# A change to a kernel

A Trainium2 kernel in raw Bass. Each change is traced through the code before it is run; then its result is given, and at the end why.

## The inputs

From the reference program:

~~~python
D_MODEL = 1024
BATCH = 1
SEQ = 1024
DEPTH = 1
POOL_WIDTH = D_MODEL // 2
POOL_GROUPS = 4
POOL_GROUP_DIM = POOL_WIDTH // POOL_GROUPS
POOL_WINDOWS = (2, 4, 8, 16)
N_HEADS = 8
HEAD_DIM = 64
ATTN_WIDTH = N_HEADS * HEAD_DIM
KV_DIM = HEAD_DIM
IDX_HEADS = 8
IDX_DIM = 64
TOPK_MAX = 256
ROPE_THETA = 500000.0
ROT_DIM = HEAD_DIM // 4
Q_BLOCK = 128
EPS = 1e-6
IN_SIZES = (
    POOL_WIDTH,
    POOL_WIDTH,
    ATTN_WIDTH,
    KV_DIM,
    KV_DIM,
    ATTN_WIDTH,
    IDX_HEADS * IDX_DIM,
    IDX_DIM,
    IDX_HEADS,
    D_MODEL,
    D_MODEL,
)
IN_WIDTH = 2 * POOL_WIDTH + 2 * ATTN_WIDTH + 2 * KV_DIM + IDX_HEADS * IDX_DIM + IDX_DIM + IDX_HEADS + 2 * D_MODEL
kernel_name = "hybrid_pool_dsa_gated_block"
_drawn_inputs = setup_inputs
def setup_inputs(seed: int = 0) -> dict:
    key = jax.random.key(seed)
    ks = jax.random.split(key, 16)
    f32 = jnp.float32
    x = jax.random.normal(ks[0], (BATCH, SEQ, D_MODEL), f32)
    c = jax.random.normal(ks[1], (BATCH, D_MODEL), f32)
    offsets = jax.random.randint(ks[2], (BATCH, 1), 0, 1024, dtype=jnp.int32)
    positions = offsets + jnp.arange(SEQ, dtype=jnp.int32)[None, :]
    w_ada = jax.random.normal(ks[3], (DEPTH, D_MODEL, 3 * D_MODEL), f32) * (0.5 * D_MODEL ** -0.5)
    b_ada = jax.random.normal(ks[4], (DEPTH, 3 * D_MODEL), f32) * 0.02
    norm_gain = 1.0 + 0.02 * jax.random.normal(ks[5], (DEPTH, D_MODEL), f32)
    w_in = jax.random.normal(ks[6], (DEPTH, D_MODEL, IN_WIDTH), f32) * D_MODEL ** -0.5
    w_pool_group = jax.random.normal(ks[7], (DEPTH, POOL_GROUPS, POOL_GROUP_DIM, POOL_GROUP_DIM), f32) * POOL_GROUP_DIM ** -0.5
    pool_scale = 1.0 + 0.02 * jax.random.normal(ks[8], (DEPTH, POOL_WIDTH), f32)
    q_norm_gain = 1.0 + 0.02 * jax.random.normal(ks[9], (DEPTH, HEAD_DIM), f32)
    k_norm_gain = 1.0 + 0.02 * jax.random.normal(ks[10], (DEPTH, HEAD_DIM), f32)
    w_branch_a = jax.random.normal(ks[11], (DEPTH, POOL_WIDTH, D_MODEL), f32) * POOL_WIDTH ** -0.5
    w_branch_b = jax.random.normal(ks[12], (DEPTH, ATTN_WIDTH, D_MODEL), f32) * ATTN_WIDTH ** -0.5
    w_out = jax.random.normal(ks[13], (DEPTH, D_MODEL, D_MODEL), f32) * D_MODEL ** -0.5
    return {"x": x, "c": c, "positions": positions, "w_ada": w_ada, "b_ada": b_ada,
            "norm_gain": norm_gain, "w_in": w_in, "w_pool_group": w_pool_group,
            "pool_scale": pool_scale, "q_norm_gain": q_norm_gain, "k_norm_gain": k_norm_gain,
            "w_branch_a": w_branch_a, "w_branch_b": w_branch_b, "w_out": w_out}
def setup_inputs(seed=0):
    import zlib
    import numpy as np
    out = dict(_drawn_inputs(seed))
    spreads = {}
    factors = {'b_ada': 6.435,
     'norm_gain': 8.0,
     'pool_scale': 8.0,
     'q_norm_gain': 8.0,
     'k_norm_gain': 8.0}
    for name, (base, spread) in spreads.items():
        noise = np.random.default_rng([zlib.crc32(name.encode()), seed]).standard_normal(out[name].shape)
        drawn = base * np.exp(spread * noise) if base else spread * noise
        out[name] = __import__('jax').numpy.asarray(drawn.astype(out[name].dtype))
    for name, factor in factors.items():
        out[name] = (out[name] * factor).astype(out[name].dtype)
    return out
~~~

## The kernel

This version passes the check below. Parts that the changes do not touch are left out, as marked.

~~~python
from contextlib import ExitStack
import numpy as np
import concourse.bass as bass
from concourse import mybir
F32, F32R, BF16, I32, U8 = (mybir.dt.float32, mybir.dt.float32r, mybir.dt.bfloat16, mybir.dt.int32, mybir.dt.uint8)
ACT, ALU, AX = mybir.ActivationFunctionType, mybir.AluOpType, mybir.AxisListType
P = 128
D = 1024
L = 1024
NT = L // P
KD = D // P
HALF = 512
H, HD = 8, 64
ROT = HD // 4
NF = ROT // 2
THETA = 500000.0
TOPK = min(256, L // 4)
FREE_BLOCKS = TOPK // P
NSEL = NT - FREE_BLOCKS
EPS = 1e-6
GROUPS = 4
KA = 512 // P
CW = 256
IDX_SCALE = float(H ** -0.5 * HD ** -0.5)
ATT_SCALE = float(HD ** -0.5)
MAGIC = 12582912.0
TWO_PI = (6.28125, 0.0019340515136718750, 1.2556416e-06)
# ... lines 28 to 31 left out
KR_KI, KR_WI, KR_K, KR_V, KR_W = 0, 64, 72, 136, 200
# ... lines 33 to 38 left out
def hybrid_layer(nc, x, c, positions, w_ada, b_ada, norm_gain, w_in, w_pool_group, pool_scale,
# ... lines 40 to 43 left out
    def cols(src, first, kt=KD):
# ... lines 45 to 65 left out
    for i in range(4):
        add(("wb", i), cols(w_branch_b, CW * i, KA))
# ... lines 68 to 73 stand in the diff
    for n, (ci, _) in enumerate(pieces):
# ... lines 75 to 90 left out
        Q_STEP[H * (b - 1) + 3], Q_STEP[H * (b - 1) + 5] = (b, 0), (b, 1)
# ... lines 92 to 101 stand in the diff
    for i in range(2):
        pp_uses += [("zb", i, t) for t in range(NT)]
# ... lines 104 to 114 left out
    PP_HT = len(pp_uses)
    pp_bank = [n % 2 for n in range(PP_HT)]
# ... lines 117 to 137 left out
    pp_at = {use: n for n, use in enumerate(pp_uses)}
    pp_prev, pp_done, pp_sig = [], [], []
    last_in, na, nv, full = {}, 0, 0, 0
    for n, use in enumerate(pp_uses):
# ... lines 142 to 144 left out
        by_dve = not by_act or use[0] == "yb"
# ... lines 146 to 151 stand in the diff
        name = [k for k, v in name_of.items() if v == ci][0]
# ... lines 153 to 178 left out
    pt_at, pt_done, na, nv = {}, [], 0, 0
    for n, (key, who) in enumerate(pt_uses):
        pt_at[key] = n
# ... lines 182 to 188 left out
    ps_at, ps_done, na, nv = {}, [], 0, 0
    for n, (key, who) in enumerate(ps_uses):
        ps_at[key] = n
        na += who == "a"
        nv += who == "v"
# ... lines 194 to 199 stand in the diff
        def sb(name, shape, dt=F32):
            return alloc(ctx, name, shape, dt)
        def sem(name):
            return ctx.enter_context(nc.semaphore(name))
        ident = sb("ident", [P, P])
        ident_b = sb("ident_b", [P, P], BF16)
        prefix = sb("prefix", [P, L], BF16)
        diag_bias = sb("diag_bias", [P, P], BF16)
        ident_r = sb("ident_r", [P, P], F32R)
        ones = sb("ones", [P, P])
        col = sb("col", [P, 28])
        pos_col = sb("pos_col", [P, NT])
        gains = sb("gains", [P, 2 * HD])
        c_col = sb("c_col", [P, KD])
        c_silu = sb("c_silu", [P, KD])
        shift = sb("shift", [P, 2 * KD])
        gmul = sb("gmul", [P, KD])
        rot_c = sb("rot_c", [P, NT, ROT])
        rot_s = sb("rot_s", [P, NT, ROT])
        ssx, rx, nx = sb("ssx", [P, NT]), sb("rx", [P, NT]), sb("nx", [P, NT])
        ssq, rq, nq = sb("ssq", [P, NT * H]), sb("rq", [P, NT * H]), sb("nq", [P, NT * H])
# ... lines 221 to 233 left out
        w_hi, w_lo = sb("w_hi", [P, 2, KD, CW], F32R), sb("w_lo", [P, 2, KD, CW], F32R)
        def zone(kib, *tenants):
# ... lines 236 to 239 left out
            sb(f"zone_{kib}".replace(".", "_"), [P, int(kib * 256)])
# ... lines 241 to 247 stand in the diff
                q_stk=alloc(s, "q_stk", [P, H, 2 * HD], F32R), qT=alloc(s, "qT", [P, 2, H, P], F32R),
                prob=alloc(s, "prob", [P, 3, L]),
# ... lines 250 to 257 left out
        (h_raw, wg_raw, col_rows, pos_i, pos_f, gain_row, angle, turns, reduced, trig), score, (y_row, prob_3) = zone(
            16.5, tenants_start,
# ... lines 260 to 266 stand in the diff
                kr = alloc(k, "kr", [P, NT, KR_W])
# ... lines 268 to 273 left out
            qi = alloc(s, "qi", [P, NSEL, H * HD])
# ... lines 275 to 312 left out
        (x_in, xT, ada_acc, kv_hi, kv_lo), ta, tc = zone(70.5, tenants_first, tenants_a, tenants_c)
        q_all, qi, kiT, qi_stk, qiT, kr, kst, rel, zb_out, q_sq = ta
# ... lines 315 to 319 left out
        pp = [ctx.enter_context(nc.psum_tensor(f"pp{i}", [P, 512], F32)) for i in range(2)]
        pt = [ctx.enter_context(nc.psum_tensor(f"pt{i}", [P, 512], F32)) for i in range(2)]
        ps = [ctx.enter_context(nc.psum_tensor(f"ps{i}", [P, 1024], F32)) for i in range(2)]
        q_dram = nc.dram_tensor("q_spill", [L, H * HD], F32).ap()
        zb_dram = nc.dram_tensor("zb_spill", [L, H * HD], F32).ap()
        sga_dram = nc.dram_tensor("sga_spill", [D, L], F32).ap()
        sgb_dram = nc.dram_tensor("sgb_spill", [D, L], F32).ap()
# ... lines 327 to 334 stand in the diff
        w_hi_done, w_lo_done = sem("w_hi_done"), sem("w_lo_done")
# ... lines 336 to 344 stand in the diff
        var_ready = sem("var_ready")
# ... lines 346 to 375 left out
        def wait_out(eng, n):
            if OUT_HOME[n] == "pt":
                eng.wait_ge(pt_full, pt_at[("out", n)] + 1)
                return pt[pt_at[("out", n)] % 2]
            if OUT_HOME[n] == "pp":
                eng.wait_ge(pp_full, pp_sig[pp_at[("out", n)]])
# ... lines 382 to 392 stand in the diff
            sp.dma_start(col_rows[0:8, :], norm_gain.rearrange("a (r p) -> (a r) p", p=P)).then_inc(cols_in, 16)
            sp.dma_start(col_rows[8:12, :], pool_scale.rearrange("a (r p) -> (a r) p", p=P)).then_inc(cols_in, 16)
            sp.dma_start(col_rows[12:28, :], b_ada[:, 0:2 * D].rearrange("a (r p) -> (a r) p", p=P)).then_inc(cols_in, 16)
            sp.dma_start(pos_i[:], positions.rearrange("a (r p) -> (a r) p", p=P)).then_inc(cols_in, 16)
            sp.dma_start(gain_row[:, 0:HD], q_norm_gain).then_inc(rows_in, 16)
            sp.dma_start(gain_row[:, HD:2 * HD], k_norm_gain).then_inc(rows_in, 16)
            ada = w_ada.rearrange("(p k) n -> p k n", k=KD)
            def load_piece(n):
                ci, p = pieces[n]
                if n >= RAW:
                    sp.wait_ge(w_lo_done, n - RAW + 1)
                for src, first, width, to in chunks[ci][1]:
                    view = src.rearrange("(k p) n -> p k n", p=P)
                    sp.dma_start(w_raw[:, n % RAW, :, to:to + width],
# ... lines 407 to 426 stand in the diff
                m, f = UNITS[u]
                r = (2 * i + m) * P
                if n >= 4:
                    sp.wait_ge(ma_out[n % 4], 16 * (n // 4))
# ... lines 431 to 450 left out
            def load_z(b):
                if b >= 2:
                    sp.wait_ge(y_done, 2 * (b - 1))
                sp.dma_start(z_row[:, b % 2, :], zb_dram[b * P:(b + 1) * P, :]).then_inc(z_in[b % 2], 16)
            def load_x_row(n):
                i, t = n // NT, n % NT
                if n >= 4:
# ... lines 458 to 464 stand in the diff
                load_sga(n)
            load_piece(nxt)
            sp.wait_ge(pp_full, PP_HT)
            sp.wait_ge(q_spilled, 16 * NT)
# ... lines 469 to 520 left out
        def split_home(n):
            ci, p = pieces[n]
            width = sum(w for _, _, w, _ in chunks[ci][1])
            if ci == name_of["kv"]:
                return kv_hi[:, 4 * p:4 * p + 4, :], kv_lo[:, 4 * p:4 * p + 4, :], w_raw[:, n % RAW, :, 0:width]
            return (w_hi[:, slot(ci), 4 * p:4 * p + 4, 0:width], w_lo[:, slot(ci), 4 * p:4 * p + 4, 0:width],
                    w_raw[:, n % RAW, :, 0:width])
        def split_piece_hi(act, n):
            hi, _, raw = split_home(n)
            act.wait_ge(raw_in[n % RAW], raw_ready[n])
            nc.scalar.activation(hi, raw, ACT.Copy).then_inc(w_hi_done, 1)
        def split_piece_lo(pool, n):
            hi, lo, raw = split_home(n)
            pool.wait_ge(w_hi_done, n + 1)
            nc.gpsimd.tensor_tensor(lo, raw, hi.bitcast(F32), ALU.subtract).then_inc(w_lo_done, 1)
# ... lines 536 to 551 left out
        MERGE_AFTER = {HEADS + 5: 0, HEADS + 6: 1}
# ... lines 553 to 559 stand in the diff
        @block.tensor
        def _(pe):
            def pp_claim(use):
                n = pp_at[use]
                if pp_prev[n] is not None:
                    wait_done(pe, pp_done[pp_prev[n]], pp_free_a, pp_free_v)
                return pp[pp_bank[n]]
# ... lines 567 to 571 left out
            def ps_claim(key):
                n = ps_at[key]
                if n >= 2:
                    wait_done(pe, ps_done[n - 2], ps_free_a, ps_free_v)
                return ps[n % 2]
            def product(o, a_hi, a_lo, b_hi, b_lo, first, last):
                nc.tensor.matmul(o, a_hi, b_hi, start=first, stop=False)
                nc.tensor.matmul(o, a_hi, b_lo, start=False, stop=False)
# ... lines 580 to 588 stand in the diff
                o = pp_claim(use)
                s, tok, ch = slot(ci), slice(f * HALF, (f + 1) * HALF), slice(m * P, (m + 1) * P)
# ... lines 591 to 593 left out
                last.then_inc(pp_full, 1)
            def yb_transposes(b):
                pe.wait_ge(y_done, 2 * b + 2)
                o = pt_claim(("yb", b)) if b >= YB_PT else pp_claim(("yb", b))
# ... lines 598 to 604 stand in the diff
            nc.tensor.transpose(o[:, 32:32 + NT], pos_f[:], ident[0:NT, 0:NT]).then_inc(pt_full, 1)
            pe.wait_ge(rows_in, 32)
            o = pt_claim("gains")
            nc.tensor.matmul(o[:, 0:2 * HD], ones[0:1, :], gain_row[:], start=True, stop=True).then_inc(pt_full, 1)
# ... lines 609 to 662 stand in the diff
                for k in range(KD):
                    if first and k % 4 == 0:
# ... lines 665 to 677 stand in the diff
# ... lines 678 to 707 left out
                rows_tile("qi", i, t)
# ... lines 709 to 890 left out
            for i in range(4):
                ci = name_of[("wo", i)]
                pe.wait_ge(w_lo_done, pieces_through[ci])
                for t in range(NT):
# ... lines 895 to 898 left out
                    tok = slice(t * P, (t + 1) * P)
# ... lines 900 to 904 left out
        def _(act):
            for t in range(NT // 2):
                act.dma_start(x_in[:, t, :], x[t * P:(t + 1) * P, :]).then_inc(x_tile_in[t], 16)
            act.wait_ge(consts, 1)
# ... lines 909 to 914 stand in the diff
            def square(t):
                act.wait_ge(x_tile_in[t], 16)
                junk_x = (h_raw if t >= NT // 2 else xT)[:, 0:2, :].rearrange("p a q -> p (a q)")
                nc.scalar.activation(junk_x, x_in[:, t, :], ACT.Square, accum_out=ssx[:, t:t + 1]).then_inc(ssx_done, 1)
                act.drain()
            def sqrt_half(f):
# ... lines 921 to 955 stand in the diff
            def pooled_round(g):
                act.wait_ge(ua_used, g + 1)
                nc.scalar.activation(yT_hi[:, g, :], win[:, 0, :], ACT.Copy).then_inc(pooled_hi, 1)
            def yb_hi(b):
                o = pt_take(("yb", b)) if b >= YB_PT else pp_take(("yb", b))
# ... lines 961 to 992 stand in the diff
            def q_tile(i, t):
                o = pp_take(("q", i, t))
                nc.scalar.activation(q_all[:, t, i * CW:(i + 1) * CW], o[:, 0:CW], ACT.Copy).then_inc(pp_free_a, 1)
# ... lines 996 to 1228 left out
        def _(pool):
# ... lines 1230 to 1243 left out
            gp.affine_select(out=diag_bias[:], in_=diag_bias[:], compare_op=ALU.is_ge, fill=NEG_BIAS, base=0,
                             pattern=[[-1, P]], channel_multiplier=1)
# ... lines 1246 to 1259 stand in the diff
            gp.tensor_tensor(wg_lo[:], wg_raw[:], wg_hi[:].bitcast(F32), ALU.subtract).then_inc(wg_lo_done, 1)
# ... lines 1261 to 1273 left out
            def ya_rest(n):
                g, f = n // 2, n % 2
                tok = slice(f * HALF, (f + 1) * HALF)
                pool.wait_ge(ya_hi, n + 1)
                nc.gpsimd.tensor_tensor(yT_lo[:, g, tok], z_silu[:, g % 2, tok], yT_hi[:, g, tok].bitcast(F32),
                                        ALU.subtract).then_inc(ya_lo, 1)
# ... lines 1280 to 1286 stand in the diff
                    qi_split_lo(FREE_BLOCKS)
# ... lines 1288 to 1294 left out
            def causal_scores(b):
                pool.wait_ge(block_scored, b - FREE_BLOCKS + 1)
                own = slice(score_at(b) + b * P, score_at(b) + (b + 1) * P)
# ... lines 1298 to 1430 left out
        def _(dve):
            v = nc.vector
            for k in range(31):
                v.memset(bit_i[:, k:k + 1], 1 << (30 - k))
# ... lines 1435 to 1552 stand in the diff
            v.tensor_copy(rot_c[:, :, NF:ROT], cos)
            v.tensor_scalar(rot_s[:, :, 0:NF], sin, -1.0, None, ALU.mult)
            v.tensor_copy(rot_s[:, :, NF:ROT], sin)
# ... lines 1556 to 1562 stand in the diff
            tmp_b = score[:, NT * ROT:2 * NT * ROT].rearrange("p (t r) -> p t r", r=ROT)
# ... lines 1564 to 1719 left out
                    dve.sem_inc(pt_free_v if OUT_HOME[n] == "pt" else pp_free_v, 1)
# ... lines 1721 to 1803 left out
~~~

## The check

Each version is built for the chip and then run in the instruction-level simulator with its race detector on. The run must end, and the outputs must be finite and agree with the reference within bounds. A version can fail by a data race, a semaphore race, a deadlock, NaN or inf, wrong values, a read of memory that it has not written, or a refusal by the build. The simulator fills memory that was never written with NaN and refuses most reads of bytes that still belong to an earlier tile.

## Change 1, to the kernel above

~~~diff
--- before.py
+++ after.py
@@ -68,6 +68,7 @@
     for i in range(4):
         add(("wo", i), cols(w_out, CW * i))
     pieces = [(ci, p) for ci, (kt, _) in enumerate(chunks) for p in range(kt // 4)]
+    pieces[3], pieces[4] = pieces[4], pieces[3]
     pieces_through = [sum(k // 4 for k, _ in chunks[:ci + 1]) for ci in range(len(chunks))]
     RAW = 3
     raw_ready, got = [], [0] * RAW
@@ -92,10 +93,9 @@
     assert all(i >= max(H * b + 15, max(WA_STEP) + 1) for i, b in YB_STEP.items())
     assert len(YB_STEP) == NT and max(WA_STEP) < min(YB_STEP)
     pp_uses = []
-    EARLY = [(0, 2), (0, 3), (1, 2), (1, 3)]
+    EARLY = [2, 3]
     LATE = [(0, 4), (0, 5), (0, 6), (0, 7), (1, 4), (1, 5), (1, 6), (1, 7)]
-    pp_uses += [("kv", 0, 0), ("kv", 0, 1)] + [("qi", i, t) for i, t in EARLY]
-    pp_uses += [("kv", 0, 4), ("kv", 0, 5)] + [("qi", i, t) for i, t in LATE]
+    pp_uses += [("qi2", t) for t in EARLY] + [("qi", i, t) for i, t in LATE]
     Q_ORDER = [(0, 0), (0, 1), (1, 0), (1, 1)] + [(i, t) for t in range(2, NT) for i in range(2)]
     Q_FIRST = 4
     pp_uses += [("q", i, t) for i, t in Q_ORDER]
@@ -146,6 +146,8 @@
         na, nv, full = na + by_act, nv + by_dve, full + (use[0] != "pv")
         pp_done.append((na if by_act else 0, nv if by_dve else 0))
         pp_sig.append(full)
+    def qi_last(t):
+        return ("qi2", t) if t in EARLY else ("qi", 1, t)
     def slot(ci):
         return (ci - 1) % 2
     def chunk_done(ci):
@@ -194,6 +196,8 @@
         ps_done.append((na if who == "a" else 0, nv if who == "v" else 0))
     def ps_value(key):
         return ps_at[key] + 1
+    PAIRS = KD // 2
+    PE_ROWS = [[0, 1, 4, 5, 6], [0, 4, 5, 6], [4, 5], [4, 5]]
     with ExitStack() as ctx:
         def alloc(stack, name, shape, dt=F32):
             return stack.enter_context(nc.sbuf_tensor(name, shape, dt))
@@ -241,7 +245,7 @@
             return got
         ada_w, (hT_hi, hT_lo), att, (mT_hi, mT_lo) = zone(
             64,
-            lambda s: alloc(s, "ada_w", [P, KD, 2 * D]),
+            lambda s: (alloc(s, "ada_w0", [P, KD, L]), alloc(s, "ada_w1", [P, KD, L])),
             lambda s: (alloc(s, "hT_hi", [P, KD, L], F32R), alloc(s, "hT_lo", [P, KD, L], F32R)),
             lambda s: dict(
                 q_row=alloc(s, "q_row", [P, H * HD]), z_row=alloc(s, "z_row", [P, 2, H * HD]),
@@ -260,7 +264,7 @@
             lambda s: alloc(s, "score", [P, score_at(NT)]),
             lambda s: (alloc(s, "y_row", [P, Y_ROWS, H * HD]), alloc(s, "prob_3", [P, L])))
         def tenants_first(s):
-            return (alloc(s, "x_in", [P, NT, D]), alloc(s, "xT", [P, KD, HALF]), alloc(s, "ada_acc", [P, 2 * D]),
+            return (alloc(s, "x_in", [P, NT, D]), alloc(s, "xT", [P, KD, HALF]), alloc(s, "ada_acc", [P, 2, HALF]),
                     alloc(s, "kv_hi", [P, KD, KR_W], F32R), alloc(s, "kv_lo", [P, KD, KR_W], F32R))
         def tenants_a(s):
             with ExitStack() as k:
@@ -327,8 +331,7 @@
         ma_dram = nc.dram_tensor("ma_spill", [D, L], F32).ap()
         c_in, cols_in, rows_in, group_in = sem("c_in"), sem("cols_in"), sem("rows_in"), sem("group_in")
         x_tile_in = [sem(f"x_tile_in{t}") for t in range(NT)]
-        ada_in = [sem(f"ada_in{k}") for k in range(KD)]
-        ada_end = [sem(f"ada_end{i}") for i in range(4)]
+        ada_in = [[sem(f"ada_in{p}_{r}") for r in range(2)] for p in range(PAIRS)]
         raw_in = [sem(f"raw_in{i}") for i in range(RAW)]
         consts = sem("consts")
         dve_ready = sem("dve_ready")
@@ -336,9 +339,10 @@
         pp_full, pp_free_a, pp_free_v = sem("pp_full"), sem("pp_free_a"), sem("pp_free_v")
         pt_full, pt_free_a, pt_free_v = sem("pt_full"), sem("pt_free_a"), sem("pt_free_v")
         ps_full, ps_free_a, ps_free_v = sem("ps_full"), sem("ps_free_a"), sem("ps_free_v")
-        ada_sum = sem("ada_sum")
+        ada_sum, ada_used_p = sem("ada_sum"), sem("ada_used_p")
+        mod_full, mod_read, gmul_ready = sem("mod_full"), sem("mod_read"), sem("gmul_ready")
         c_silu_done, ssx_done, sqrt_done, trig_done = sem("c_silu_done"), sem("ssx_done"), sem("sqrt_done"), sem("trig_done")
-        xn_done, h_raw_done = sem("xn_done"), sem("h_raw_done")
+        xn_a, xn_v, h_raw_done = sem("xn_a"), sem("xn_v"), sem("h_raw_done")
         hT_hi_done, hT_lo_v, hT_lo_p = sem("hT_hi_done"), sem("hT_lo_v"), sem("hT_lo_p")
         wg_hi_done, wg_lo_done = sem("wg_hi_done"), sem("wg_lo_done")
         qi_roped, kst_ready = sem("qi_roped"), sem("kst_ready")
@@ -382,11 +386,10 @@
                 return pp[0]
             eng.wait_ge(out_full, n + 1)
             return ps[0][:, HALF:2 * HALF]
-        V_POS, V_COL, V_SIN = 1, 2, 3
-        V_MEAN, V_RSQRT = {0: 4, 1: 6}, {0: 5, 1: 7}
-        ADA_COLS = 2 * D // P
-        ADA_PE = 1
-        PARTS = ADA_PE + 1
+        V_POS, V_SIN = 1, 6
+        V_MEAN, V_RSQRT = {0: 2, 1: 4}, {0: 3, 1: 5}
+        def ada_rows(p):
+            return ada_w[p % 2][:, :, HALF:2 * HALF]
         @block.sync
         def _(sp):
             sp.dma_start(c_col[:], c.rearrange("a (p k) -> p (a k)", k=KD)).then_inc(c_in, 16)
@@ -407,20 +410,26 @@
                                  view[:, 4 * p:4 * p + 4, first:first + width]).then_inc(raw_in[n % RAW], 16)
             def load_x(t):
                 sp.dma_start(x_in[:, t, :], x[t * P:(t + 1) * P, :]).then_inc(x_tile_in[t], 16)
+            def load_ada(p):
+                if p >= 2:
+                    sp.wait_ge(ada_sum, p - 1)
+                    sp.wait_ge(ada_used_p, p - 1)
+                for r in range(2):
+                    for part in range(2):
+                        sp.dma_start(ada_rows(p)[:, 4 * r:4 * r + 4, part * CW:(part + 1) * CW],
+                                     ada[:, 4 * r:4 * r + 4, part * D + p * CW:part * D + (p + 1) * CW]).then_inc(ada_in[p][r], 16)
             load_piece(0)
             load_piece(1)
-            for k in range(KD - 1):
-                sp.dma_start(ada_w[:, k, :], ada[:, k, 0:2 * D]).then_inc(ada_in[k], 16)
-            for i in range(4):
-                ch = slice(i * HALF, (i + 1) * HALF)
-                sp.dma_start(ada_w[:, KD - 1, ch], ada[:, KD - 1, ch]).then_inc(ada_end[i], 16)
             load_piece(2)
-            load_x(4)
-            load_x(5)
+            load_ada(0)
             load_piece(3)
-            load_x(6)
-            load_x(7)
+            load_ada(1)
             load_piece(4)
+            load_ada(2)
+            load_piece(5)
+            load_ada(3)
+            for t in range(NT // 2, NT):
+                load_x(t)
             sp.dma_start(wg_raw[:], w_group.rearrange("g c d -> c g d")).then_inc(group_in, 16)
             def load_sga(n):
                 i, u = n // 4, n % 4
@@ -458,7 +467,7 @@
                     sp.wait_ge(o_row_done, n - 3)
                 sp.dma_start(x_row[:, n % 4, :], x[t * P:(t + 1) * P, i * CW:(i + 1) * CW]).then_inc(x_row_in[n % 4], 16)
             first_wa = pieces_through[name_of[("wa", 0)] - 1]
-            for n in range(5, first_wa + 4):
+            for n in range(6, first_wa + 4):
                 load_piece(n)
             nxt = first_wa + 4
             for n in range(3):
@@ -553,7 +562,6 @@
         assert sum(WB_AFTER.values()) == 3 * KA
         Q_STEPS = 2
         assert Q_STEPS * NSEL * H == (2 * NT - Q_FIRST) * KD
-        SPLIT_BY_V = 4
         NORM_IN = range(FREE_BLOCKS, FREE_BLOCKS + 4)
         NORM_TILE = {b: b - FREE_BLOCKS for b in NORM_IN}
         NORM_LATE = range(len(NORM_IN), NT)
@@ -580,9 +588,6 @@
                 return nc.tensor.matmul(o, a_lo, b_hi, start=False, stop=last)
             def rows_step(o, t, ci, k, width):
                 s, tok = slot(ci), slice(t * P, (t + 1) * P)
-                if ci == name_of["kv"]:
-                    return product(o[:, 0:KR_W], hT_hi[:, k, tok], hT_lo[:, k, tok], kv_hi[:, k, :], kv_lo[:, k, :],
-                                   k == 0, k == KD - 1)
                 return product(o[:, 0:width], hT_hi[:, k, tok], hT_lo[:, k, tok],
                                w_hi[:, s, k, 0:width], w_lo[:, s, k, 0:width], k == 0, k == KD - 1)
             def channels(use, ci, m, f, act_hi, act_lo, kt):
@@ -598,7 +603,11 @@
                 for j in range(4):
                     last = nc.tensor.transpose(o[:, j * P:(j + 1) * P], y_row[:, b % Y_ROWS, j * P:(j + 1) * P], ident[:])
                 last.then_inc(pt_full if b >= YB_PT else pp_full, 1)
+            def keep_warm(n):
+                for _ in range(n):
+                    nc.tensor.matmul(pp[1][:], ident_b[:], prefix[:, 0:512], start=True, stop=True)
             pe.wait_ge(consts, 1)
+            keep_warm(8)
             pe.wait_ge(dve_ready, V_POS)
             o = pt_claim("cols")
             nc.tensor.transpose(o[:, 0:28], col_rows[:], ident[0:28, 0:28])
@@ -609,54 +618,54 @@
             def h_transposes(n):
                 f, k = n // KD, n % KD
                 if k == 0:
-                    pe.wait_ge(xn_done, NT // 2 * (f + 1))
+                    pe.wait_ge(xn_a, NT // 4 * (f + 1))
+                    pe.wait_ge(xn_v, NT // 4 * (f + 1))
                 o = pt_claim(("h", n))
                 for j in range(4):
                     last = nc.tensor.transpose(o[:, j * P:(j + 1) * P], x_in[:, 4 * f + j, k * P:(k + 1) * P], ident[:])
                 last.then_inc(pt_full, 1)
             modulation = ps_claim("ada")
-            def keep_warm(n):
-                for _ in range(n):
-                    nc.tensor.matmul(pp[1][:], ident_b[:], prefix[:, 0:512], start=True, stop=True)
-            def ada_columns(k, first, end):
-                for j in range(first, end):
-                    nc.tensor.matmul(modulation[:, k * ADA_COLS + j:k * ADA_COLS + j + 1], ada_w[:, k, j * P:(j + 1) * P],
-                                     c_silu[:, k:k + 1], start=True, stop=True)
-            pe.wait_ge(c_silu_done, 1)
-            pe.wait_ge(ada_in[0], 16)
-            ada_columns(0, 0, ADA_COLS)
-            for n in range(KD):
-                h_transposes(n)
-            keep_warm(12)
-            for i in range(4):
-                pe.wait_ge(ada_sum, i + 1)
-                for j in range(4 * i, 4 * i + 4):
-                    last = nc.tensor.matmul(modulation[:, ADA_PE * ADA_COLS + j:ADA_PE * ADA_COLS + j + 1],
-                                            ada_acc[:, j * P:(j + 1) * P], ones[:, 0:1], start=True, stop=True)
-            last.then_inc(ps_full, 1)
-            keep_warm(4)
-            def kv_half(f):
-                ci = name_of["kv"]
-                o = [pp_claim(("kv", 0, 4 * f)), pp_claim(("kv", 0, 4 * f + 1))]
-                both = ps_claim(("kv2", f))
-                o += [both[:, 0:HALF], both[:, HALF:2 * HALF]]
-                for k in range(KD):
-                    if f == 0 and k % 4 == 0:
-                        pe.wait_ge(w_lo_done, k // 4 + 1)
-                    if f == 1 and k + 2 < KD:
-                        h_transposes(KD + k + 2)
-                    pe.wait_ge(hT_hi_done, KD * f + k + 1)
-                    if f == 0:
-                        pe.wait_ge(hT_lo_v, k + 1)
-                    elif k % 2 == 0:
-                        pe.wait_ge(hT_lo_v, KD + k // 2 + 1)
-                    else:
-                        pe.wait_ge(hT_lo_p, (k + 1) // 2)
+            def mod_column(p, j):
+                at = HALF * (p % 2) + j
+                return modulation[:, at:at + 1]
+            def ada_columns(p):
+                if p >= 2:
+                    pe.wait_ge(mod_read, p - 1)
+                for r in PE_ROWS[p]:
+                    pe.wait_ge(ada_in[p][r // 4], 32)
                     for j in range(4):
-                        last = rows_step(o[j], 4 * f + j, ci, k, KR_W)
-                        if k == KD - 1 and j < 2:
-                            last.then_inc(pp_full, 1)
-                last.then_inc(ps_full, 1)
+                        last = nc.tensor.matmul(mod_column(p, j), ada_rows(p)[:, r, j * P:(j + 1) * P], c_silu[:, r:r + 1],
+                                                start=(r == PE_ROWS[p][0] and j == 0), stop=False)
+                last.then_inc(ada_used_p, 1)
+            def ada_total(p):
+                pe.wait_ge(ada_sum, p + 1)
+                for j in range(4):
+                    last = nc.tensor.matmul(mod_column(p, j), ada_acc[:, p % 2, j * P:(j + 1) * P], ones[:, 0:1],
+                                            start=False, stop=(j == 3))
+                last.then_inc(mod_full, 1)
+            def kv_step(o, f, k):
+                pe.wait_ge(hT_hi_done, KD * f + k + 1)
+                if f == 0:
+                    pe.wait_ge(hT_lo_p, k + 1)
+                elif k % 2 == 0:
+                    pe.wait_ge(hT_lo_v, k // 2 + 1)
+                else:
+                    pe.wait_ge(hT_lo_p, KD + (k + 1) // 2)
+                for j in range(4):
+                    tok = slice((4 * f + j) * P, (4 * f + j + 1) * P)
+                    last = product(o[:, j * CW:j * CW + KR_W], hT_hi[:, k, tok], hT_lo[:, k, tok], kv_hi[:, k, :],
+                                   kv_lo[:, k, :], k == 0 and j % 2 == 0, k == KD - 1 and j % 2 == 1)
+                if k == KD - 1:
+                    last.then_inc(ps_full, 1)
+            def early_step(k):
+                pe.wait_ge(w_lo_done, 4 if k < 4 else 6)
+                for t in EARLY:
+                    o = pp_claim(("qi2", t)) if k == 0 else pp[pp_bank[pp_at[("qi2", t)]]]
+                    tok = slice(t * P, (t + 1) * P)
+                    last = product(o[:], hT_hi[:, k, tok], hT_lo[:, k, tok], w_hi[:, :, k, :], w_lo[:, :, k, :],
+                                   k == 0, k == KD - 1)
+                    if k == KD - 1:
+                        last.then_inc(pp_full, 1)
             def rows_tile(kind, i, t, first=False):
                 ci = name_of[(kind, i)]
                 o = pp_claim((kind, i, t))
@@ -665,13 +674,28 @@
                         pe.wait_ge(w_lo_done, pieces_through[ci - 1] + k // 4 + 1)
                     last = rows_step(o, t, ci, k, CW)
                 last.then_inc(pp_full, 1)
-            kv_half(0)
-            for i, t in EARLY:
-                rows_tile("qi", i, t, first=t == 2)
-                if (i, t) == (1, 2):
-                    h_transposes(KD)
-                    h_transposes(KD + 1)
-            kv_half(1)
+            pe.wait_ge(c_silu_done, 1)
+            ada_columns(0)
+            h_transposes(0)
+            h_transposes(1)
+            ada_total(0)
+            both = ps_claim(("kv2", 0))
+            for p in range(PAIRS):
+                pe.wait_ge(w_lo_done, 1 if p < PAIRS // 2 else 2)
+                kv_step(both, 0, 2 * p)
+                kv_step(both, 0, 2 * p + 1)
+                h_transposes(2 * p + 2)
+                h_transposes(2 * p + 3)
+                if p + 1 < PAIRS:
+                    ada_columns(p + 1)
+                    ada_total(p + 1)
+                early_step(2 * p)
+                early_step(2 * p + 1)
+            both = ps_claim(("kv2", 1))
+            for k in range(KD):
+                if k + 2 < KD:
+                    h_transposes(KD + k + 2)
+                kv_step(both, 1, k)
             def key_transposes(kind, s, f):
                 pe.wait_ge(kst_ready, 1 if kind == "ki" else 2)
                 o = pt_claim((kind, s, f))
@@ -909,6 +933,7 @@
             nc.scalar.activation(ident_r[:], ident[:], ACT.Copy)
             act.wait_ge(c_in, 16)
             nc.scalar.activation(c_silu[:], c_col[:], ACT.Silu).then_inc(c_silu_done, 1)
+            nc.scalar.activation(nq[:, 0:1], ones[:, 0:1], ACT.Sqrt)
             def pt_take(key):
                 act.wait_ge(pt_full, pt_at[key] + 1)
                 return pt[pt_at[key] % 2]
@@ -921,35 +946,37 @@
                 act.wait_ge(dve_ready, V_MEAN[f])
                 nc.scalar.activation(rx[:, 4 * f:4 * f + 4], ssx[:, 4 * f:4 * f + 4], ACT.Sqrt).then_inc(sqrt_done, 1)
             def scale(t):
-                nc.scalar.activation(x_in[:, t, :], x_in[:, t, :], ACT.Copy, scale=rx[:, t:t + 1]).then_inc(xn_done, 1)
+                nc.scalar.activation(x_in[:, t, :], x_in[:, t, :], ACT.Copy, scale=rx[:, t:t + 1]).then_inc(xn_a, 1)
             square(0)
             square(1)
+            sqrt_half(0)
             split_piece_hi(act, 0)
-            square(2)
             split_piece_hi(act, 1)
-            square(3)
-            act.wait_ge(dve_ready, V_SIN)
-            nc.scalar.activation(trig[:], reduced[:], ACT.Sin).then_inc(trig_done, 1)
-            sqrt_half(0)
             act.wait_ge(dve_ready, V_RSQRT[0])
-            for t in range(NT // 2):
-                scale(t)
-            for n in range(KD):
-                o = pt_take(("h", n))
-                nc.scalar.activation(xT[:, n, :], o[:], ACT.Copy).then_inc(pt_free_a, 1)
+            scale(0)
+            scale(1)
+            split_piece_hi(act, 2)
+            split_piece_hi(act, 3)
             def ht_hi(n):
                 f, k = n // KD, n % KD
-                act.wait_ge(h_raw_done, n + 1)
+                if f == 0:
+                    o = pt_take(("h", n))
+                    act.wait_ge(gmul_ready, k // 2 + 1)
+                    nc.scalar.activation(xT[:, k, :], o[:], ACT.Identity, scale=gmul[:, k:k + 1],
+                                         bias=shift[:, k:k + 1]).then_inc(pt_free_a, 1)
+                    act.wait_ge(pt_free_a, pt_done[pt_at[("h", n)]][0])
+                else:
+                    act.wait_ge(h_raw_done, k + 1)
                 nc.scalar.activation(hT_hi[:, k, f * HALF:(f + 1) * HALF], h_raw[:, n % 4, :] if f else xT[:, k, :],
                                      ACT.Copy).then_inc(hT_hi_done, 1)
-            SQUARE_AFTER = {1: 4, 2: 5, 4: 6, 6: 7}
-            for n in range(KD):
-                ht_hi(n)
-                if n in SQUARE_AFTER:
-                    square(SQUARE_AFTER[n])
-                if n == 5:
-                    split_piece_hi(act, 2)
-            split_piece_hi(act, 3)
+            for p in range(PAIRS):
+                ht_hi(2 * p)
+                ht_hi(2 * p + 1)
+                if p < 2:
+                    split_piece_hi(act, 4 + p)
+                if p == 2:
+                    square(4)
+                    square(5)
             def pp_take(use):
                 act.wait_ge(pp_full, pp_sig[pp_at[use]])
                 return pp[pp_bank[pp_at[use]]]
@@ -961,32 +988,27 @@
                 nc.scalar.activation(yT_hi[:, :, b * P:(b + 1) * P], o[:].rearrange("p (k q) -> p k q", q=P),
                                      ACT.Copy).then_inc(pt_free_a if b >= YB_PT else pp_free_a, 1)
             def kv_tiles(f):
-                for t in range(4 * f, 4 * f + 2):
-                    o = pp_take(("kv", 0, t))
-                    nc.scalar.activation(kr[:, t, :], o[:, 0:KR_W], ACT.Copy).then_inc(pp_free_a, 1)
                 act.wait_ge(ps_full, ps_value(("kv2", f)))
-                o = ps[ps_at[("kv2", f)] % 2][:].rearrange("p (t w) -> p t w", t=2)
-                nc.scalar.activation(kr[:, 4 * f + 2:4 * f + 4, :], o[:, :, 0:KR_W], ACT.Copy).then_inc(ps_free_a, 1)
+                o = ps[ps_at[("kv2", f)] % 2][:].rearrange("p (t w) -> p t w", w=CW)
+                nc.scalar.activation(kr[:, 4 * f:4 * f + 4, :], o[:, :, 0:KR_W], ACT.Copy).then_inc(ps_free_a, 1)
             def qi_tile(i, t):
                 o = pp_take(("qi", i, t))
                 nc.scalar.activation(qi[:, t - FREE_BLOCKS, i * CW:(i + 1) * CW], o[:, 0:CW],
                                      ACT.Copy).then_inc(pp_free_a, 1)
-            kv_tiles(0)
             sqrt_half(1)
-            split_piece_hi(act, 4)
-            split_piece_hi(act, 5)
-            qi_tile(0, 2)
             act.wait_ge(dve_ready, V_RSQRT[1])
             scale(4)
             scale(5)
-            qi_tile(0, 3)
-            scale(6)
-            scale(7)
-            qi_tile(1, 2)
+            kv_tiles(0)
             ht_hi(KD)
-            qi_tile(1, 3)
-            for n in range(KD + 1, 2 * KD):
+            ht_hi(KD + 1)
+            for t in EARLY:
+                o = pp_take(("qi2", t))
+                nc.scalar.activation(qi[:, t - FREE_BLOCKS, :], o[:], ACT.Copy).then_inc(pp_free_a, 1)
+            for n in range(KD + 2, 2 * KD):
                 ht_hi(n)
+            act.wait_ge(dve_ready, V_SIN)
+            nc.scalar.activation(trig[:], reduced[:], ACT.Sin).then_inc(trig_done, 1)
             act.wait_ge(group_in, 16)
             nc.scalar.activation(wg_hi[:], wg_raw[:], ACT.Copy).then_inc(wg_hi_done, 1)
             kv_tiles(1)
@@ -1246,14 +1268,19 @@
             pool.drain()
             gp.memset(rope_a[:], 0.0).then_inc(consts, 1)
             def ht_lo(n):
-                k = n - KD
+                f, k = n // KD, n % KD
                 pool.wait_ge(hT_hi_done, n + 1)
-                tok = slice(HALF, 2 * HALF)
-                gp.tensor_tensor(hT_lo[:, k, tok], h_raw[:, n % 4, :], hT_hi[:, k, tok].bitcast(F32),
+                tok = slice(f * HALF, (f + 1) * HALF)
+                gp.tensor_tensor(hT_lo[:, k, tok], h_raw[:, n % 4, :] if f else xT[:, k, :], hT_hi[:, k, tok].bitcast(F32),
                                  ALU.subtract).then_inc(hT_lo_p, 1)
-            pool.wait_ge(dve_ready, V_RSQRT[1])
-            for n in range(SPLIT_BY_V, 6):
+            for n in range(3):
                 split_piece_lo(pool, n)
+            for p in range(PAIRS):
+                ht_lo(2 * p)
+                ht_lo(2 * p + 1)
+                if p < 2:
+                    pool.wait_ge(w_lo_done, 4 + p)
+                    split_piece_lo(pool, 4 + p)
             for n in range(KD + 1, 2 * KD, 2):
                 ht_lo(n)
             pool.wait_ge(wg_hi_done, 1)
@@ -1280,7 +1307,7 @@
             pool.wait_ge(trig_done, 2)
             for n in range(NSEL):
                 t = n + FREE_BLOCKS
-                pool.wait_ge(pp_free_a, pp_at[("qi", 1, t)] + 1)
+                pool.wait_ge(pp_free_a, pp_at[qi_last(t)] + 1)
                 rope(qi[:, n, :].rearrange("p (h d) -> p h d", d=HD), t).then_inc(qi_roped, 1)
                 pool.wait_ge(qi_roped, n + 1)
                 if n == 1:
@@ -1435,118 +1462,138 @@
                 v.memset(bit_f[:, k:k + 1], float(1 << (30 - k)))
             v.memset(bit_i[:, 31:32], 0)
             v.memset(bit_f[:, 31:32], 0.0)
+            def square(t):
+                dve.wait_ge(x_tile_in[t], 16)
+                v.tensor_tensor_reduce(ada_acc[:].rearrange("p a q -> p (a q)"), x_in[:, t, :], x_in[:, t, :], 1.0, 0.0,
+                                       ALU.mult, ALU.add, ssx[:, t:t + 1])
+                dve.drain()
+            def mean_half(f):
+                ts = slice(4 * f, 4 * f + 4)
+                dve.wait_ge(ssx_done, NT // 4 * (f + 1))
+                v.tensor_scalar(ssx[:, ts], ssx[:, ts], 1.0 / D, EPS, ALU.mult, ALU.add).then_inc(dve_ready, 1)
+            def rsqrt_step(y, mean, tmp):
+                v.reciprocal(y, y)
+                dve.drain()
+                v.tensor_tensor(tmp, y, y, ALU.mult)
+                dve.drain()
+                v.tensor_tensor(tmp, tmp, mean, ALU.mult)
+                dve.drain()
+                v.tensor_scalar(tmp, tmp, -0.5, 1.5, ALU.mult, ALU.add)
+                dve.drain()
+                v.tensor_tensor(y, y, tmp, ALU.mult)
+                dve.drain()
+            def rsqrt_half(f):
+                ts = slice(4 * f, 4 * f + 4)
+                dve.wait_ge(sqrt_done, 2 if f else 1)
+                rsqrt_step(rx[:, ts], ssx[:, ts], nx[:, ts])
+                v.tensor_copy(nx[:, ts], rx[:, ts]).then_inc(dve_ready, 1)
+            def scale(t):
+                v.tensor_scalar(x_in[:, t, :], x_in[:, t, :], rx[:, t:t + 1], None, ALU.mult).then_inc(xn_v, 1)
+            def split_piece_v(n):
+                hi, lo, raw = split_home(n)
+                dve.wait_ge(w_hi_done, n + 1)
+                dve.wait_ge(w_lo_done, n)
+                v.tensor_tensor(lo, raw, hi.bitcast(F32), ALU.subtract).then_inc(w_lo_done, 1)
+            def ada_fold(p):
+                acc, rows = ada_acc[:, p % 2, :], ada_rows(p)
+                own = [r for r in range(KD) if r not in PE_ROWS[p]]
+                for r in own:
+                    dve.wait_ge(ada_in[p][r // 4], 32)
+                    if r == own[0]:
+                        ins = v.tensor_scalar(acc, rows[:, r, :], c_silu[:, r:r + 1], None, ALU.mult)
+                    else:
+                        ins = v.scalar_tensor_tensor(acc, rows[:, r, :], c_silu[:, r:r + 1], acc, ALU.mult, ALU.add)
+                    if r != own[-1]:
+                        dve.drain()
+                ins.then_inc(ada_sum, 1)
+            def ada_finish(p):
+                dve.wait_ge(mod_full, p + 1)
+                at, ks = HALF * (p % 2), slice(2 * p, 2 * p + 2)
+                ins = v.tensor_tensor(shift[:].rearrange("p (s k) -> p s k", s=2)[:, :, ks],
+                                      ps[0][:, at:at + 4].rearrange("p (s k) -> p s k", s=2),
+                                      col[:, 12:28].rearrange("p (s k) -> p s k", s=2)[:, :, ks], ALU.add)
+                ins.then_inc(mod_read, 1)
+                dve.drain()
+                v.tensor_tensor(gmul[:, ks], shift[:, KD + 2 * p:KD + 2 * p + 2], col[:, ks], ALU.mult).then_inc(gmul_ready, 1)
+            square(2)
+            square(3)
             dve.wait_ge(cols_in, 64)
             v.tensor_copy(pos_f[:], pos_i[:]).then_inc(dve_ready, 1)
+            mean_half(0)
             dve.wait_ge(pt_full, pt_at["cols"] + 1)
             v.tensor_copy(col[:], pt[0][:, 0:28])
             v.tensor_copy(pos_col[:], pt[0][:, 32:32 + NT]).then_inc(pt_free_v, 1)
             dve.wait_ge(pt_full, pt_at["gains"] + 1)
             v.tensor_copy(gains[:], pt[1][:, 0:2 * HD]).then_inc(pt_free_v, 1)
-            dve.drain()
-            v.tensor_scalar(nx[:], pos_col[:], 0.0, None, ALU.add).then_inc(dve_ready, 1)
-            for k in range(NF):
-                v.tensor_scalar(angle[:, :, k], pos_col[:], float(np.float32(THETA ** (-2.0 * k / ROT))), None, ALU.mult)
-            dve.drain()
-            ang = angle[:].rearrange("p t f -> p (t f)")
-            v.tensor_scalar(turns[:, 0, :], ang, float(1 / (2 * np.pi)), MAGIC, ALU.mult, ALU.add)
-            v.tensor_scalar(turns[:, 1, :], ang, float(1 / (2 * np.pi)), 0.25, ALU.mult, ALU.add)
-            dve.drain()
-            v.tensor_scalar(turns[:, 1, :], turns[:, 1, :], MAGIC, None, ALU.add)
-            dve.drain()
-            v.tensor_scalar(turns[:], turns[:], MAGIC, None, ALU.subtract)
-            dve.drain()
-            for s in range(2):
-                v.scalar_tensor_tensor(reduced[:, s, :], turns[:, s, :], -TWO_PI[0], ang, ALU.mult, ALU.add)
-            for part in TWO_PI[1:]:
-                dve.drain()
-                v.scalar_tensor_tensor(reduced[:], turns[:], -part, reduced[:], ALU.mult, ALU.add)
-            dve.drain()
-            v.tensor_scalar(reduced[:, 1, :], reduced[:, 1, :], float(np.pi / 2), None, ALU.add)
-            dve.drain()
-            v.tensor_scalar(reduced[:], reduced[:], 3.1415925, -3.1415925, ALU.min, ALU.max).then_inc(dve_ready, 1)
-            def rsqrt_step(y, mean, tmp):
-                v.reciprocal(y, y)
-                dve.drain()
-                v.tensor_tensor(tmp, y, y, ALU.mult)
-                dve.drain()
-                v.tensor_tensor(tmp, tmp, mean, ALU.mult)
-                dve.drain()
-                v.tensor_scalar(tmp, tmp, -0.5, 1.5, ALU.mult, ALU.add)
-                dve.drain()
-                v.tensor_tensor(y, y, tmp, ALU.mult)
-                dve.drain()
-            def ada_product(k, cols=slice(0, 2 * D)):
-                c = c_silu[:, k:k + 1]
-                if k == ADA_PE:
-                    return v.tensor_scalar(ada_acc[:, cols], ada_w[:, k, cols], c, None, ALU.mult)
-                dve.drain()
-                return v.scalar_tensor_tensor(ada_acc[:, cols], ada_w[:, k, cols], c, ada_acc[:, cols], ALU.mult, ALU.add)
+            rsqrt_half(0)
+            scale(2)
+            scale(3)
+            v.tensor_scalar(col[:, 12 + KD:28], col[:, 12 + KD:28], 1.0, None, ALU.add)
             dve.wait_ge(c_silu_done, 1)
-            def mean_half(f):
-                ts = slice(4 * f, 4 * f + 4)
-                dve.wait_ge(ssx_done, NT if f else NT // 2)
-                v.tensor_scalar(ssx[:, ts], ssx[:, ts], 1.0 / D, EPS, ALU.mult, ALU.add).then_inc(dve_ready, 1)
-            def rsqrt_half(f):
-                ts = slice(4 * f, 4 * f + 4)
-                dve.wait_ge(sqrt_done, 2 if f else 1)
-                rsqrt_step(rx[:, ts], ssx[:, ts], nx[:, ts])
-                v.tensor_copy(nx[:, ts], rx[:, ts]).then_inc(dve_ready, 1)
-            def split_piece_v(n):
-                hi, lo, raw = split_home(n)
-                dve.wait_ge(w_hi_done, n + 1)
-                v.tensor_tensor(lo, raw, hi.bitcast(F32), ALU.subtract).then_inc(w_lo_done, 1)
-            split_piece_v(0)
-            split_piece_v(1)
-            mean_half(0)
-            rsqrt_half(0)
-            for k in range(ADA_PE, KD - 1):
-                dve.wait_ge(ada_in[k], 16)
-                ada_product(k)
-            v.tensor_scalar(col[:, 12 + KD:28], col[:, 12 + KD:28], 1.0, None, ALU.add)
-            for i in range(4):
-                dve.wait_ge(ada_end[i], 16)
-                ada_product(KD - 1, slice(i * HALF, (i + 1) * HALF)).then_inc(ada_sum, 1)
-            dve.wait_ge(ps_full, 1)
-            v.tensor_reduce(shift[:], ps[0][:, 0:PARTS * ADA_COLS].rearrange("p (i j) -> p j i", i=PARTS), AX.X,
-                            ALU.add).then_inc(ps_free_v, 1)
-            dve.drain()
-            v.tensor_tensor(shift[:], shift[:], col[:, 12:28], ALU.add)
-            dve.drain()
-            v.tensor_tensor(gmul[:], shift[:, KD:2 * KD], col[:, 0:KD], ALU.mult)
-            dve.drain()
-            def ht_lo(j):
-                f, k = j // KD, j % KD
-                tok = slice(f * HALF, (f + 1) * HALF)
-                dve.wait_ge(hT_hi_done, j + 1)
-                v.tensor_tensor(hT_lo[:, k, tok], h_raw[:, j % 4, :] if f else xT[:, k, :], hT_hi[:, k, tok].bitcast(F32),
-                                ALU.subtract).then_inc(hT_lo_v, 1)
-            for k in range(KD + 1):
-                if k < KD:
-                    if k == 0:
-                        dve.wait_ge(pt_free_a, pt_done[pt_at[("h", KD - 1)]][0])
-                    v.tensor_scalar(xT[:, k, :], xT[:, k, :], gmul[:, k:k + 1], shift[:, k:k + 1],
-                                    ALU.mult, ALU.add).then_inc(h_raw_done, 1)
-                if k:
-                    ht_lo(k - 1)
-                if k == KD - 1:
-                    split_piece_v(2)
+            ada_fold(0)
+            ada_finish(0)
             split_piece_v(3)
+            for p in range(1, PAIRS):
+                ada_fold(p)
+                ada_finish(p)
+            dve.wait_ge(mod_read, PAIRS)
+            dve.sem_inc(ps_free_v, 1)
+            square(6)
+            square(7)
             mean_half(1)
             rsqrt_half(1)
-            for n in range(KD, 2 * KD):
-                k = n % KD
+            scale(6)
+            scale(7)
+            def trig_angles():
+                for k in range(NF):
+                    v.tensor_scalar(angle[:, :, k], pos_col[:], float(np.float32(THETA ** (-2.0 * k / ROT))), None, ALU.mult)
+                dve.drain()
+            ang = angle[:].rearrange("p t f -> p (t f)")
+            def trig_turns():
+                v.tensor_scalar(turns[:, 0, :], ang, float(1 / (2 * np.pi)), MAGIC, ALU.mult, ALU.add)
+                v.tensor_scalar(turns[:, 1, :], ang, float(1 / (2 * np.pi)), 0.25, ALU.mult, ALU.add)
+                dve.drain()
+                v.tensor_scalar(turns[:, 1, :], turns[:, 1, :], MAGIC, None, ALU.add)
+                dve.drain()
+                v.tensor_scalar(turns[:], turns[:], MAGIC, None, ALU.subtract)
+                dve.drain()
+            def trig_reduce():
+                for s in range(2):
+                    v.scalar_tensor_tensor(reduced[:, s, :], turns[:, s, :], -TWO_PI[0], ang, ALU.mult, ALU.add)
+                for part in TWO_PI[1:]:
+                    dve.drain()
+                    v.scalar_tensor_tensor(reduced[:], turns[:], -part, reduced[:], ALU.mult, ALU.add)
+                dve.drain()
+            def trig_clip():
+                v.tensor_scalar(reduced[:, 1, :], reduced[:, 1, :], float(np.pi / 2), None, ALU.add)
+                dve.drain()
+                v.tensor_scalar(reduced[:], reduced[:], 3.1415925, -3.1415925, ALU.min, ALU.max).then_inc(dve_ready, 1)
+            def ht_lo(k):
+                tok = slice(HALF, 2 * HALF)
+                dve.wait_ge(hT_hi_done, KD + k + 1)
+                v.tensor_tensor(hT_lo[:, k, tok], h_raw[:, k % 4, :], hT_hi[:, k, tok].bitcast(F32),
+                                ALU.subtract).then_inc(hT_lo_v, 1)
+            trig_angles()
+            for k in range(KD):
+                n = KD + k
                 dve.wait_ge(pt_full, pt_at[("h", n)] + 1)
-                if n >= KD + 4:
-                    if n % 2 == 0:
-                        dve.wait_ge(hT_lo_v, KD + (n - KD - 4) // 2 + 1)
+                if k >= 4:
+                    if k % 2 == 0:
+                        dve.wait_ge(hT_lo_v, (k - 4) // 2 + 1)
                     else:
-                        dve.wait_ge(hT_lo_p, (n - KD - 5) // 2 + 1)
-                v.tensor_scalar(h_raw[:, n % 4, :], pt[pt_at[("h", n)] % 2][:], gmul[:, k:k + 1], shift[:, k:k + 1],
+                        dve.wait_ge(hT_lo_p, KD + (k - 5) // 2 + 1)
+                v.tensor_scalar(h_raw[:, k % 4, :], pt[pt_at[("h", n)] % 2][:], gmul[:, k:k + 1], shift[:, k:k + 1],
                                 ALU.mult, ALU.add).then_inc(h_raw_done, 1)
-                dve.wait_ge(h_raw_done, n + 1)
+                dve.wait_ge(h_raw_done, k + 1)
                 dve.sem_inc(pt_free_v, 1)
-                if n % 2 == 0:
-                    ht_lo(n)
+                if k % 2 == 0:
+                    ht_lo(k)
+                if k == 1:
+                    trig_turns()
+                if k == 3:
+                    trig_reduce()
+                if k == 5:
+                    trig_clip()
             dve.wait_ge(trig_done, 1)
             sin, cos = (trig[:, s, :].rearrange("p (t f) -> p t f", f=NF) for s in range(2))
             v.tensor_copy(rot_c[:, :, 0:NF], cos)
@@ -1556,7 +1603,6 @@
             dve.drain()
             v.tensor_copy(nq[:, 0:1], rx[:, 0:1]).then_inc(trig_done, 1)
             dve.wait_ge(wg_lo_done, 1)
-            dve.wait_ge(pp_free_a, pp_at[("kv", 0, 5)] + 1)
             dve.wait_ge(ps_free_a, ps_done[ps_at[("kv2", 1)]][0])
             ki, kk, vv = kr[:, :, KR_KI:KR_KI + HD], kr[:, :, KR_K:KR_K + HD], kr[:, :, KR_V:KR_V + HD]
             tmp_a = score[:, 0:NT * ROT].rearrange("p (t r) -> p t r", r=ROT)
~~~

### Trace

1. Hunks in order.
 - `pieces[3]`/`pieces[4]` swapped.
 - `pp_uses` starts with two `("qi2", t)` uses; `kv` leaves pp; `qi_last` added.
 - `PAIRS`, `PE_ROWS` added.
 - `ada_w` becomes two [P, 8, 1024] buffers, `ada_acc` becomes [P, 2, 512].
 - Semaphores: `ada_in[p][r]`, `ada_used_p`, `mod_full`, `mod_read`, `gmul_ready`, `xn_a`/`xn_v`; `ada_end`, `xn_done` go.
 - `V_*` renumbered; `load_ada`; sync load order.
 - PE: `keep_warm(8)` moved up, `ada_columns`/`ada_total`, `kv_step`, `early_step`, a paired loop.
 - ACT: a Sqrt into `nq`, reordered squares, scales and splits, `ht_hi` from PSUM, `kv_tiles` from ps only.
 - Pool: first-half `ht_lo`, splits 0-2, 4, 5. DVE: squares, folds, finishes, split 3, trig moved into the second half.

2. Pieces. kv gives pieces 0 and 1; qi0 has (1,0),(1,1), qi1 has (2,0),(2,1). After the swap, piece 2=(1,0), 3=(2,0), 4=(1,1), 5=(2,1). `pe.wait_ge(w_lo_done, 4 if k < 4 else 6)` therefore covers both slots for k<4. Increment order: Pool 0, 1, 2; DVE 3 after `dve.wait_ge(w_lo_done, n)` = 3; Pool 4 after `w_lo_done` 4; Pool 5 after 5. The values are ordered across engines. `w_hi[:, :, k, :]` is 2×256 = 512 columns, matching `o[:]` and `qi[:, t - 2, :]`.

3. `dve_ready`: pos_f 1, mean 0 2, rsqrt 0 3, mean 1 4, rsqrt 1 5, clip 6. These match `V_POS, V_SIN = 1, 6` and both dictionaries. `ssx_done` comes only from ACT: 2 after squares 0 and 1, 4 after 4 and 5, as `NT // 4 * (f + 1)` asks. The DVE squares drain before the mean.

4. Could the ada DMA land on live hT? `ada_rows(p)` takes columns 512:1024 of each buffer; first-half hT uses 0:512 at the same offsets, so they are disjoint. Second-half `ht_hi(8)` waits `h_raw_done` 1, which DVE gives after all four folds and after `pt_full` for h8; PE issued `ada_columns(3)` before h8, and matmuls complete in program order. The reload for p=2 waits `ada_sum` 1 and `ada_used_p` 1, for p=3 both at 2. Two DMAs per `ada_in[p][r]` give 32, the waited value.

5. Modulation PSUM. Column p lies in bank p%2 of `ps[0]` (512 fp32 per bank). `start` holds only for the first row with j=0. As the PSUM page of the Trainium skill says, that clears the bank's bits, so j=1..3 overwrite at their first matmul and later ones add. p=2 waits `mod_read` 1, p=3 waits 2, so neither clears nor collides with a DVE read. The view `(s k)` maps j=0,1 to shift 2p,2p+1 and j=2,3 to scale. The kv tiles use two per bank with `j % 2 == 0` starting each, columns 0:200 and 256:456; the same rule serves them.

6. `ada_acc`: fold(2) reuses plane 0 after finish(0) waited `mod_full` 1, so PE has read it. `gmul` follows a drain after `shift`, and ACT waits `gmul_ready` k//2+1. Junk squares on `ada_acc` come before fold(0) or after finish(3).

7. First-half progress. PE: columns(0), h0, h1, total(0) needs `ada_sum` 1. DVE reaches fold(0) after `sqrt_done` 1, which ACT gives after squares 0 and 1 and mean 0. finish(0) then gives `gmul_ready` 1, ACT takes h0 and h1, PE passes `kv_step(both, 0, 0)` and goes on to h2 and h3. At p=2 PE does h6, h7, columns(3) and total(3). At p=3 it finishes kv half 0, then h8 waits `xn_a` 4 and `xn_v` 4; ACT reaches scale(5) after the loop with `V_RSQRT[1]`, DVE reaches scale(7). No cycle so far.

8. Now the ps signals. Which instructions increment `ps_full`? The removed block had `last.then_inc(ps_full, 1)` for the ada result, paired with the removed DVE line `dve.wait_ge(ps_full, 1)`. The new `ada_total` ends in `last.then_inc(mod_full, 1)` and `ada_columns` in `ada_used_p`. `dve.sem_inc(ps_free_v, 1)` touches only the free side. In this stretch only `kv_step` at `k == KD - 1` increments `ps_full`.

9. Was the expected count lowered too? `modulation = ps_claim("ada")` still needs `ps_at["ada"]`, so ada remains in the ps list. It is claimed first, was read as `ps[0]` with `ps_full` 1, hence index 0. The definition of `ps_uses` is left out, but it is unchanged. kv2,0 has index 1, and `ps_value` is still `ps_at[key] + 1` = 2.

10. Follow it. After kv half 0, `ps_full` = 1. ACT runs scale(4), scale(5), then `kv_tiles(0)`: `act.wait_ge(ps_full, ps_value(("kv2", f)))` = 2. The next `ps_full` increment is at the end of kv half 1. PE there does h10 and `kv_step(both, 1, 0)`, whose first line waits `hT_hi_done` ≥ 9. The ninth increment is ACT's `ht_hi(KD)`, which stands after `kv_tiles(0)` in ACT's FIFO. ACT waits for PE and PE waits for ACT.

11. Can another engine free it? DVE writes `h_raw` for k=0 and then waits `hT_hi_done` 9 in `ht_lo(0)`. Pool's `ht_lo(9)` waits `hT_hi_done` 10. Later ps users on PE stand behind the blocked `kv_step`. Nothing raises `ps_full`.

12. Remaining places. `keep_warm(8)` writes `pp[1]` before its first claim, on PE's own queue. The `nq` write precedes DVE's by ACT order and later waits. How `by_act` classifies `"qi2"` is left out, and so are the remaining `ps_full` users. `ada_acc` shrinks, so that zone gains room.

13. Weighing: the missing ps increment bites on every schedule, at ACT's first kv evacuation, and no ordering fault was found before it. The forecast is a hang with ACT at `ps_full` 2 and PE at `hT_hi_done` 9. The residual doubt is in the unseen ps list.

Verdict before the run: it deadlocks (chance of passing: 4 in 100).

### Result

The version deadlocked.

~~~text
DeadlockException: Deadlock detected!
simulate(): machine quiescent with 24 timeline(s) still parked — deadlock:
  core 0 I-102: parked on SemWait { wait: SyncWait { sync_type: semaphore, id: 126, ant_name: Some("w_lo_done"), wait_mode: sem_ge_imm, wait_value: Some(7), wait_reg: None }, receive_overhead_ns: 0 }
  core 0 I-6375: parked on SemWait { wait: SyncWait { sync_type: semaphore, id: 133, ant_name: Some("ps_full"), wait_mode: sem_ge_imm, wait_value: Some(2), wait_reg: None }, receive_overhead_ns: 8 }
  core 0 I-737: parked on SemWait { wait: SyncWait { sync_type: semaphore, id: 148, ant_name: Some("hT_hi_done"), wait_mode: sem_ge_imm, wait_value: Some(9), wait_reg: None }, receive_overhead_ns: 12 }
[cut]
~~~

## Trying a fix

Steps 8 to 11 found this fault. `I-6375` is the `kv_tiles(0)` wait for `ps_full` 2 and `I-737` the `kv_step` wait for `hT_hi_done` 9. Changing `ada_total` to signal `mod_full` set it off. A repair must return the ada use's one `ps_full` completion.

~~~diff
--- before.py
+++ after.py
@@ -643,5 +643,5 @@
                     last = nc.tensor.matmul(mod_column(p, j), ada_acc[:, p % 2, j * P:(j + 1) * P], ones[:, 0:1],
                                             start=False, stop=(j == 3))
-                last.then_inc(mod_full, 1)
+                last.then_inc(ps_full if p == PAIRS - 1 else mod_full, 1)
             def kv_step(o, f, k):
                 pe.wait_ge(hT_hi_done, KD * f + k + 1)
@@ -1508,5 +1508,5 @@
                 ins.then_inc(ada_sum, 1)
             def ada_finish(p):
-                dve.wait_ge(mod_full, p + 1)
+                dve.wait_ge(ps_full if p == PAIRS - 1 else mod_full, 1 if p == PAIRS - 1 else p + 1)
                 at, ks = HALF * (p % 2), slice(2 * p, 2 * p + 2)
                 ins = v.tensor_tensor(shift[:].rearrange("p (s k) -> p s k", s=2)[:, :, ks],
~~~

The last `ada_total` now makes `ps_full` 1 and kv half 0 makes it 2, so `kv_tiles(0)` passes and `ht_hi(KD)` follows. DVE reads pair 3 after `ps_full` 1; the kv increment it does not count comes later on the same engine, which is safe. `mod_full` stops at 3, and its printed waits stop there too. The risks are left-out lines: how `by_act` treats `qi2`, and which tiles share the bytes moved by the smaller `ada_acc`. Chance of passing: 75 in 100.

The patched version passed the check.

The pass confirms that `ps_full` again matches the ada use's index; the patched version was not run on a chip. "Changing `ada_total`" is loosely put: `ada_total` is new in change 1 and replaced the block that ended in `last.then_inc(ps_full, 1)`. The patch cures the fault and gives up nothing of the overlap that the change set out to add: pair 3 merely signals another semaphore. "A repair must return" is too strong, since the value that `ps_value` returns is another place to mend. The pass also settles the two risks from left-out lines in this check.

## Why change 1 failed

The deciding rule comes from the code: a wait can pass only if increments that do not themselves stand behind that wait can bring the semaphore to its value. Before the change, the ada block's own `last.then_inc(ps_full, 1)` made `ps_at[key] + 1` the right count for the two kv2 uses after it.

On a chip the failing version would hang too: the Trainium skill's page on debugging hangs lists unsatisfiable semaphore waits as a cause. It was not run there.

The trace in hindsight. The forecast of a deadlock was right. Steps 8 to 10 decided it, and they hold.

Step 9 rested on the left-out `ps_uses` list and inferred ada's index 0 from the claim order and the old read of `ps[0]`; the wait value in the message agrees. Step 12 left open how `by_act` treats `"qi2"` and who else uses `ps_full`. The patched version, which changes only pair 3's signal and its wait, shows that neither stopped the simulator check.

To carry over. When a change moves one use in a numbered series of claims to another semaphore, recount every wait value derived from the claim index, because that use still takes an index but no longer gives an increment.
